# A change to a kernel

A Trainium2 kernel in Tile. Each change is traced through the code before it is run; then its result is given, and at the end why.

## The inputs

From the reference program:

~~~python
D_MODEL = 1024
BATCH = 1
SEQ = 512
DEPTH = 1
DEC_BATCH = 8
DEC_SEQ = 4
PAST_LEN = 512
PAGE_SIZE = 128
N_HEADS = 16
HEAD_DIM = D_MODEL // N_HEADS
N_KV_HEADS = 4
GROUP = N_HEADS // N_KV_HEADS
KV_WIDTH = N_KV_HEADS * HEAD_DIM
L_CMP = 32
L_SLC = 64
N_SEL = 16
WINDOW = 512
N_BRANCH = 3
CMP_HIDDEN = 2 * HEAD_DIM
C_CONV = D_MODEL // 2
CONV_W = 31
D_FFN = -(-(8 * D_MODEL) // (3 * 256)) * 256
Q_WIDTH = N_HEADS * HEAD_DIM
N_IN = Q_WIDTH + 6 * KV_WIDTH + N_HEADS * N_BRANCH + 2 * C_CONV + 2 * D_MODEL
SPLITS = (Q_WIDTH,
          Q_WIDTH + 6 * KV_WIDTH,
          Q_WIDTH + 6 * KV_WIDTH + N_HEADS * N_BRANCH,
          Q_WIDTH + 6 * KV_WIDTH + N_HEADS * N_BRANCH + 2 * C_CONV)
ATTN_SCALE = HEAD_DIM ** -0.5
SLC_Q_BLOCK = 64
WIN_Q_BLOCK = 128
EPS = 1e-6
FORCE_BONUS = 1e4
NEG_SCORE = -1e9
kernel_name = 'nsa_conformer_hybrid_step'
_drawn_inputs = setup_inputs
def setup_inputs(seed: int = 0) -> dict:
    key = jax.random.key(seed)
    ks = jax.random.split(key, 24)
    def nrm(k, shape, scale=1.0):
        return jax.random.normal(k, shape, jnp.float32) * scale
    n_pages = PAST_LEN // PAGE_SIZE
    n_used = DEC_BATCH * n_pages
    n_pool = n_used + (n_used + 3) // 4
    wb = min(WINDOW, PAST_LEN)
    page_table = jax.random.permutation(ks[5], n_pool)[:n_used].reshape(DEC_BATCH, n_pages).astype(jnp.int32)
    return {
        'x_prompt': nrm(ks[0], (BATCH, SEQ, D_MODEL)),
        'x_sample': nrm(ks[1], (DEC_BATCH, DEC_SEQ, D_MODEL)),
        'cache_kv': nrm(ks[2], (DEPTH, n_pool, PAGE_SIZE, 4, N_KV_HEADS, HEAD_DIM)),
        'state_win': nrm(ks[3], (DEPTH, DEC_BATCH, wb, 2, N_KV_HEADS, HEAD_DIM)),
        'state_conv': nrm(ks[4], (DEPTH, DEC_BATCH, CONV_W - 1, C_CONV), 0.5),
        'page_table': page_table,
        'c_prompt': nrm(ks[6], (BATCH, D_MODEL)),
        'c_sample': nrm(ks[7], (DEC_BATCH, D_MODEL)),
        'w_ada': nrm(ks[8], (DEPTH, D_MODEL, 6 * D_MODEL), 0.5 * D_MODEL ** -0.5),
        'b_ada': nrm(ks[9], (DEPTH, 6 * D_MODEL), 0.01),
        'norm_gain': 1.0 + nrm(ks[10], (DEPTH, 4, D_MODEL), 0.02),
        'w_in': nrm(ks[11], (DEPTH, D_MODEL, N_IN), D_MODEL ** -0.5),
        'w_cmp1': nrm(ks[12], (DEPTH, 2, L_CMP * HEAD_DIM, CMP_HIDDEN), (L_CMP * HEAD_DIM) ** -0.5),
        'b_cmp1': nrm(ks[13], (DEPTH, 2, CMP_HIDDEN), 0.01),
        'w_cmp2': nrm(ks[14], (DEPTH, 2, CMP_HIDDEN, HEAD_DIM), CMP_HIDDEN ** -0.5),
        'w_dw': nrm(ks[15], (DEPTH, CONV_W, C_CONV), CONV_W ** -0.5),
        'b_dw': nrm(ks[16], (DEPTH, C_CONV), 0.01),
        'ln_conv_g': 1.0 + nrm(ks[17], (DEPTH, C_CONV), 0.02),
        'ln_conv_b': nrm(ks[18], (DEPTH, C_CONV), 0.01),
        'w_pw2': nrm(ks[19], (DEPTH, C_CONV, D_MODEL), C_CONV ** -0.5),
        'w_out': nrm(ks[20], (DEPTH, D_MODEL, D_MODEL), D_MODEL ** -0.5),
        'w_ffn_in': nrm(ks[21], (DEPTH, D_MODEL, 2 * D_FFN), D_MODEL ** -0.5),
        'w_ffn_out': nrm(ks[22], (DEPTH, D_FFN, D_MODEL), D_FFN ** -0.5),
    }
def setup_inputs(seed=0):
    import zlib
    import numpy as np
    out = dict(_drawn_inputs(seed))
    spreads = {}
    factors = {'b_ada': 3.577,
     'norm_gain': 2.695,
     'b_cmp1': 8.0,
     'b_dw': 8.0,
     'ln_conv_g': 8.0,
     'ln_conv_b': 8.0}
    for name, (base, spread) in spreads.items():
        noise = np.random.default_rng([zlib.crc32(name.encode()), seed]).standard_normal(out[name].shape)
        drawn = base * np.exp(spread * noise) if base else spread * noise
        out[name] = jnp.asarray(drawn.astype(out[name].dtype))
    for name, factor in factors.items():
        out[name] = (out[name] * factor).astype(out[name].dtype)
    return out
~~~

## The kernel

This version passes the check below. Parts that the changes do not touch are left out, as marked.

~~~python
import heapq
import math
from collections import deque
from contextlib import ExitStack
import concourse.bass as bass
import concourse.tile as tile
from concourse import mybir
from concourse._compat import with_exitstack
import concourse._compat as _compat
def _warn_once_fixed(msg, *args, **kwargs):
    pass
_compat.warn_once_per_call_stack = _warn_once_fixed
_compat.log.warn_once_per_call_stack = _warn_once_fixed
try:
    import concourse.bass as _b
    _b.log.warn_once_per_call_stack = _warn_once_fixed
except Exception:
    pass
F32 = mybir.dt.float32
F32R = mybir.dt.float32r
I32 = mybir.dt.int32
AF = mybir.ActivationFunctionType
OP = mybir.AluOpType
AX = mybir.AxisListType
PSUM = bass.MemoryType.PSUM
T = 544
HT = 272
TP = 512
NS = 32
NEG = -1e30
EPS = 1e-6
C_ID, C_ONE, C_TRI, C_MC, C_MN, C_MW, C_PC, C_MT, C_MB, C_END = 0, 128, 256, 384, 448, 704, 708, 710, 714, 716
V_BADA, V_G, V_DW, V_BDW, V_LG, V_LB, V_B1, V_W2, V_END = 0, 48, 80, 204, 208, 212, 216, 218, 346
STREAM = [("ada", i, k) for i in range(3) for k in range(8)]
# ... lines 35 to 37 left out
FIRST = {}
for _n, _e in enumerate(STREAM):
    FIRST.setdefault(_e[0] + str(_e[1]), _n)
FO_K = ((0, 8), (8, 8), (16, 6))
NG = 3
TA = 234.464
GL = (75.197, 71.425, 76.887, 69.607)
def at(g, x):
    t = TA + 14 + sum(GL[:g])
    return t + x * GL[g] / 10 if x <= 10 else t + GL[g] + (x - 10) * 6.4
TO = at(3, 10.345)
NF = 12
KEEP = at(3, 12) + 0.1
KEPT = (5, 6, 7)
LN = 164
XT = 50
TS = TO + 48 + 6 * NF
SLOT = 1.51
TG = TS + SLOT * (7 * (22 - NF // 2) + 2)
def fo_entry(ft, kg):
    return (ft // 4 * 3 + kg) * 4 + ft % 4
# ... lines 59 to 82 left out
RING = _plan()
WHEN = {e[1:]: e[0] for e in RING}
KV_ORDER = [0, 1, 2, 4, 3, 5]
@with_exitstack
def body(ctx, tc, xT, cT, cst, sel, vecs, b1row, wall, w1, pool_rows, kwin, vwin, convst, ptab,
# ... lines 88 to 91 left out
    def ev(t, f, *a):
        count[0] += 1
        heapq.heappush(heap, (t, count[0], f, a))
    def spawn(t, gen):
        def step():
            try:
                n = next(gen)
            except StopIteration:
                return
            assert n >= t
            ev(n, step)
        ev(t, step)
    def run_until(t):
        while heap and heap[0][0] < t:
            _, _, f, a = heapq.heappop(heap)
            f(*a)
    def run():
        while heap:
            _, _, f, a = heapq.heappop(heap)
            f(*a)
    cons = ctx.enter_context(tc.tile_pool(name="cons", bufs=1))
    wp = ctx.enter_context(tc.tile_pool(name="wp", bufs=1))
    ps = ctx.enter_context(tc.tile_pool(name="ps", bufs=1, space=PSUM))
    def P_mm():
        return ps.tile([128, 512], F32, name="mm", tag="mm", bufs=2)
    def P_big():
        return ps.tile([128, 2, 512], F32, name="big", tag="big", bufs=2)
    def P_sc():
        return P_big()[:, 0]
    def P_pt():
        return ps.tile([128, 512], F32, name="pt", tag="pt", bufs=1)
    def P_pv():
        return ps.tile([128, 512], F32, name="pv", tag="pv", bufs=1)
    def mm(out, lhsT, rhs, start, stop, **more):
        pe.matmul(out, lhsT, rhs, start=start, stop=stop, **more)
    def hi(dst, src, scale=1.0):
        act.activation(dst, src, AF.Copy, scale=scale)
    def lo(dst, src, h, eng=None):
        (eng or dve).tensor_sub(dst, src, h.bitcast(F32))
    mid = ExitStack()
    m2p = mid.enter_context(tc.tile_pool(name="m2p", bufs=1, side="right"))
    ho = ExitStack()
    hp = ho.enter_context(tc.tile_pool(name="hp", bufs=1, side="right"))
    cs_raw = hp.tile([128, 8, 9], F32, name="cs_raw")
    nc.sync.dma_start(cs_raw, cT.rearrange("p (k b) -> p k b", k=8))
    c = cons.tile([128, C_END], F32, name="c")
    vc = cons.tile([128, V_END], F32, name="vc")
    ident = c[:, C_ID:C_ID + 128]
    ones = c[:, C_ONE:C_ONE + 128]
    epst = cons.tile([128, 3], F32, name="epst")
    dve.memset(epst[:, 0:1], EPS * 1024)
    dve.memset(epst[:, 1:2], EPS * 512)
    NB = 3
    def is_raw(j):
        _, kind, n = RING[j]
        return kind in ("ada", "qs", "sf") or kind == "glu" and n < NG
# ... lines 148 to 164 left out
    def load_more(end=len(RING)):
        while rst["load"] < end:
            j = rst["load"]
            _, kind, n = RING[j]
            own = kind == "ada" and 15 < n < 32 and n % 2
            pl, tag, bufs = (xr, "xraw", 1) if own else (wp, "wraw", NB)
            if j < 4 + NG and j % 3:
                pl, tag, bufs = late_pools["araw"], "araw", 5
            if kind == "sf" and (n - NF) % 4 == 3:
                pl, tag, bufs = late_pools["sraw"], "sraw", 1
            if out[tag] == bufs:
                break
            out[tag] += 1
            rst["load"] = j + 1
            src, k = entry(j)
            raw = pl.tile([128, 1024], F32, name=tag, tag=tag, bufs=bufs)
            if j == 6 + NG:
                load_w1()
            nc.sync.dma_start(raw[:, :k], src)
            raws[j] = raw, k, tag
    def raw_done(*tags):
        for tag in tags:
            out[tag] -= 1
        load_more()
    def split_upto(i):
        while rst["split"] <= min(i, len(RING) - 1):
# ... lines 191 to 197 left out
            h, l = ((kp if own else wp).tile([128, 1024], F32R, name=w, tag=w, bufs=3 if own else 2) for w in ("wh", "wl"))
# ... lines 199 to 204 left out
    def take(kind, n):
        i = rst["use"]
        rst["use"] = i + 1
        assert RING[i][1:] == (kind, n), (RING[i], kind, n)
        if is_raw(i):
            return raws.pop(i)[::2]
        split_upto(i)
        j = i + 1
        while j < len(RING) and is_raw(j):
            j += 1
        if j - i <= NB - 1:
            split_upto(j)
        load_more()
        return splits.pop(i)
    def when(kind, n):
        return WHEN[kind, n]
    def zmm(psl, w, rh, rl, k0, nk, sl, start, stop):
        h, l = w
        for k in range(nk):
            mm(psl, h[:, k, :], rh[:, k0 + k, sl], start and k == 0, False)
            mm(psl, h[:, k, :], rl[:, k0 + k, sl], False, False)
        for k in range(nk):
            mm(psl, l[:, k, :], rh[:, k0 + k, sl], False, stop and k == nk - 1)
    def zhalf(kind, w, hf, rh, rl, nk, evac):
        p = P_mm()
        zmm(p[:, :HT], w, rh, rl, 0, nk, slice(hf * HT, hf * HT + HT), True, True)
        evac(p[:, :HT], hf)
    def ztile(kind, n, rh, rl, nk, evac):
        t = when(kind, n)
        def first():
            w = take(kind, n)
            zhalf(kind, w, 0, rh, rl, nk, evac)
            ev(t + 0.358 * nk, zhalf, kind, w, 1, rh, rl, nk, evac)
        ev(t, first)
    cs = hp.tile([128, 8, 32], F32, name="cs")
    dve.memset(cs, 0.0)
    adaT = cons.tile([128, 6, 8, 9], F32, name="adaT")
    ada_ps = {}
    selq = cons.tile([128, 32], F32, name="selq")
    seqs = selq[:, 0:9]
    def ada_product(p, k, raw):
        for q in range(4):
            mm(p[32 * q:32 * q + 32, 0:256], cs[:, k], raw[:, q * 256:q * 256 + 256], k == 0, k == 7)
    def ada_quarters(p):
        z = hp.tile([128, 256], F32, name="adaz", tag="adaz", bufs=2)
        act.activation(z, p[:, 0:256], AF.Copy)
        return z
    def ada_turned(z):
        p = P_pt()
        for a in range(2):
            ins = pe.transpose(p[:, a * 128:a * 128 + 128], z[:, a * 128:a * 128 + 128], ident).ins
        return ins, p[:, 0:256].rearrange("p (a q s) -> p a q s", a=2, q=4)[:, :, :, 0:9]
    def ada_bias(part):
        return vc[:, V_BADA + 8 * part:V_BADA + 8 * part + 8].rearrange("p (q a) -> p a q", a=2)
    def ada_first(qt, p, z):
        ins = pe.transpose(p[:, 128:256], z, ident).ins
        t = p[:, 128:256].rearrange("p (part a s) -> p part a s", part=2, a=2)[:, :, :, 0:9]
        bias = vc[:, V_BADA:V_BADA + 16].rearrange("p (part k) -> p part k", part=2)[:, :, 2 * qt:2 * qt + 2, None]
        dve.tensor_add(adaT[:, 0:2, 2 * qt:2 * qt + 2], t, bias.to_broadcast([128, 2, 2, 9]))
        return ins
    def ada_part(part, bank):
        def step(k):
            raw, tag = take("ada", 8 * part + k)
            if k == 0:
                ada_ps[part] = bank()
            ada_product(ada_ps[part], k, raw)
            raw_done(tag)
            split_upto(rst["use"])
            if k == 7:
                z = ada_quarters(ada_ps.pop(part))
                ev(when("ada", 8 * part + 7) + 4.968, turn, z)
        def turn(z):
            dve.tensor_add(adaT[:, part].rearrange("p (q a) b -> p a q b", a=2), ada_turned(z)[1],
                           ada_bias(part)[:, :, :, None].to_broadcast([128, 2, 4, 9]))
        for k in range(8):
            ev(when("ada", 8 * part + k), step, k)
    gains = vc[:, V_G:V_G + 32].rearrange("p (n k) -> p n k", n=4)
    def modulation(dst, part, gi, plus1):
        gb = gains[:, gi, :, None].to_broadcast([128, 8, 9])
        if plus1:
            dve.scalar_tensor_tensor(dst, adaT[:, part], 1.0, gb, op0=OP.add, op1=OP.mult)
        else:
            dve.tensor_mul(dst, adaT[:, part], gb)
    hS = hp.tile([128, 8, NS], F32, name="hS")
    hh = hp.tile([128, 8, T], F32R, name="hh", tag="hh")
    hl = hp.tile([128, 8, T], F32R, name="hl", tag="hl")
    RC = (0, 96, 176)
    def rstd_from(accs, dst, n_feat, tiles):
        nh = len(tiles)
        p = tiles[0]()
        for m, a in enumerate(accs):
            for j in range(3 * nh):
                o = j // 3 * HT + RC[j % 3]
                mm(p[0:96, j:j + 1], a[:, o:o + 96], ones[:, 0:1], m == 0 and j == 0,
                   m == len(accs) - 1 and j == 3 * nh - 1)
        r = cons.tile([96, 6], F32, name="rsT", tag="rsT", bufs=2)[:, :3 * nh]
        act.activation(r, p[0:96, 0:3 * nh], AF.Sqrt, bias=epst[0:96, 0:1] if n_feat == 1024 else epst[0:96, 1:2])
        dve.reciprocal(r, r)
        for h in range(nh):
            p = tiles[h]()
            for j, o in enumerate(RC):
                mm(p[:, o:o + 96], r[:, 3 * h + j:3 * h + j + 1].to_broadcast([96, 128]), ident[0:96, 0:96], True, True)
            if dst is None:
                return p[:, :HT]
            d = dst[h]
            act.activation(d, p[:, :HT], AF.Copy) if h == 0 else dve.tensor_copy(d, p[:, :HT])
    def norm_rows(pl, k, hf, x, rs, A, S, dst_h, dst_l, keep=None):
        n = HT if hf == 0 else HT - NS
        sl = slice(hf * HT, hf * HT + HT)
        xk, rk = x[:, sl], rs if keep is None else rs[:, sl]
        xn = pl.tile([128, HT], F32, name="xn", tag="xn", bufs=3)
        s = S[:, k, 0:1]
        dve.scalar_tensor_tensor(xn[:, :n], xk[:, :n], A[:, k, 0:1], rk[:, :n], op0=OP.mult, op1=OP.mult)
        h, l = dst_h[:, k, sl], dst_l[:, k, sl]
        act.activation(h[:, :n], xn[:, :n], AF.Identity, bias=s)
        dve.scalar_tensor_tensor(l[:, :n], xn[:, :n], s, h[:, :n].bitcast(F32), op0=OP.add, op1=OP.subtract)
    def norm_samples(pl, k0, x, rs, A, S, dst_h, dst_l, v=None):
        k1 = k0 + 4
        v = pl.tile([128, 4, NS], F32, name="xs", tag="xn", bufs=3) if v is None else v
        v4 = v.rearrange("p k (b t) -> p k b t", t=4)
        dve.tensor_mul(v, x[:, k0:k1, TP:], rs[:, None].to_broadcast([128, 4, NS]))
        dve.tensor_mul(v4, v4, A[:, k0:k1, 1:9, None].to_broadcast([128, 4, 8, 4]))
        dve.tensor_add(v4, v4, S[:, k0:k1, 1:9, None].to_broadcast([128, 4, 8, 4]))
        hi(dst_h[:, k0:k1, TP:], v)
        lo(dst_l[:, k0:k1, TP:], v, dst_h[:, k0:k1, TP:])
    A0 = cons.tile([128, 8, 9], F32, name="A0")
    idx = hp.tile([128, 32], I32, name="idx")
    pti = hp.tile([128, 32], I32, name="pti")
    ptf = hp.tile([128, 32], F32, name="ptf")
# ... lines 334 to 336 left out
    NPG = pages_.shape[0]
    SPE = mybir.EngineType.SP
    def gather(X, bq, pages=range(8)):
        for pg in pages:
            col = bq * 8 + pg
            page = nc.values_load(pti[0:1, col:col + 1], engines=[SPE], min_val=0, max_val=NPG - 1,
                                  skip_runtime_bounds_check_because="a page table holds pages of the pool")
            ins = nc.sync.dma_start(X[:, pg], pages_[bass.ds(page, 1), :, 0:512].rearrange("n r e -> (n r) e"))
        return ins.ins
    cx = ExitStack()
    xp = cx.enter_context(tc.tile_pool(name="xp", bufs=1))
    w1t, Xs, gelu = [], [], {}
    w2 = vc[:, V_W2:V_W2 + 128].rearrange("p (k d) -> p k d", k=2)
    def load_w1():
        for kd in range(2):
            t_ = xp.tile([128, 2048], F32, name="w1t", tag="w1t%d" % kd)
            nc.sync.dma_start(t_, w1[:, kd])
            w1t.append(t_.rearrange("p (l m) -> p l m", m=128))
    def load_pages(bq, pages=range(8)):
        if pages[0] == 0:
            Xs.append((m2p, xp)[bq % 2].tile([128, 8, 512], F32, name="X", tag=("m2", "X1")[bq % 2]))
        return gather(Xs[bq], bq, pages)
    h1k = xp.tile([128, 4, 8, 16], F32, name="h1k")
    h1v = xp.tile([128, 4, 2, 4, 32], F32, name="h1v")
# ... lines 361 to 374 left out
    with tc.tile_pool(name="p0", bufs=1) as p0:
        late_pools["araw"] = p0
        x0 = p0.tile([128, 8, T], F32, name="x0")
# ... lines 378 to 382 left out
        first = [xp.tile([128, 4, 1024], F32, name="first", tag="X1"), m2p.tile([128, 4, 1024], F32, name="first", tag="m2")]
        first = [first[n // 4][:, n % 4] for n in range(8)]
        load_more(1)
        for n in range(8):
            if n == 4:
                load_more(NG)
            if n == 2:
                nc.sync.dma_start(vc, vecs)
            nc.sync.dma_start(first[n], wall[n // 2][:, (n % 2) * 1024:(n % 2) * 1024 + 1024])
        load_more()
        nc.sync.dma_start(c[:, C_TRI:], cst[:, C_TRI:])
        act.activation(cs[:, :, 0:9], cs_raw, AF.Silu)
        act.activation(epst[:, 2:3], cs[:, 0, 0:1], AF.Sqrt, bias=epst[:, 0:1], scale=0.0)
        pool.memset(h1v, 0.0)
        acc = p0.tile([128, T], F32, name="acc")
        READY = (0, 1, 3)
        wt = hl[:, 7, 0:128].bitcast(F32)
        dve.memset(wt, 1.0)
        pw = P_big()[:, 0]
        def warm(n, src, dst=pw):
            for _ in range(n):
                mm(dst[:, 0:src.shape[1]], wt, src, True, True)
        warm(18, wt)
        for k in range(8):
            sq = acc if k == 0 else p0.tile([128, T], F32, name="sq", tag="sq", bufs=2)
# ... lines 408 to 412 left out
        lng = cons.tile([128, 4], F32, name="lng")
        dve.tensor_add(selq, ident[:, 0:32], ident[:, 32:64])
        for q in (64, 96):
            dve.tensor_add(selq, selq, ident[:, q:q + 32])
        w0s = []
        def gated(f):
            h = p0.tile([128, 8, 128], F32R, name="w0h", tag="w0h", bufs=NG)
            l = p0.tile([128, 8, 128], F32R, name="w0l", tag="w0l", bufs=NG)
            w0s.append((h, l))
            raw, tag = take("glu", f)
            raw = raw.rearrange("p (k m) -> p k m", k=8)
            hi(h, raw)
            lo(l, raw, h)
            raw_done(tag)
        gated(0)
        second = xp.tile([128, 4, 1024], F32, name="second", tag="X1")
        cond, zs = {}, {}
        def cond_tile(qt, j):
            if j == 0:
                cond[qt] = (P_pt, P_pv)[qt % 2]()
            n = 4 * qt + j
            raw, tag = (first[n], None) if qt < 2 else take("ada", n) if qt == 2 else (second[:, j], None)
            for i in range(2):
                for q in range(4):
                    o = 512 * i + 128 * q
                    ins = pe.matmul(cond[qt][32 * q:32 * q + 32, 0:128], cs[:, 2 * j + i], raw[:, o:o + 128],
                                    start=j == 0 and i == 0, stop=j == 3 and i == 1).ins
            if qt == 0 and j < 3:
                warm(2, raw[:, 0:128])
            if tag:
                raw_done(tag)
            if qt == 0 and j == 3:
                for m in range(4):
                    nc.sync.dma_start(second[:, m], wall[6 + m // 2][:, (m % 2) * 1024:(m % 2) * 1024 + 1024])
            if qt == 3 and j == 0:
                load_pages(0)
            if qt == 3 and j == 3:
                load_pages(1)
            return ins
        def cond_copy(qt):
            z = hp.tile([128, 128], F32, name="adaz", tag="adaz", bufs=2)
            act.activation(z, cond[qt][:, 0:128], AF.Copy)
            return z
        def cond_end(qt, z):
            ins = ada_first(qt, cond[qt], z)
            if qt == 0:
                warm(5, z)
            r = slice(2 * qt, 2 * qt + 2)
            dve.scalar_tensor_tensor(A0[:, r], adaT[:, 1, r], 1.0, gains[:, 0, r, None].to_broadcast([128, 2, 9]),
                                     op0=OP.add, op1=OP.mult)
            return ins
        last = sq
        rs = p0.tile([128, T], F32, name="rs", tag="sq", bufs=2)
# ... lines 466 to 468 left out
        for k in range(2):
            done = dve.tensor_mul(x0[:, k], x0[:, k], rs).ins
        with tc.issue_after(done):
            dve.tensor_scalar(lng, vc[:, V_LG:V_LG + 4], math.sqrt(512.0), None, op0=OP.mult)
            dve.tensor_copy(ptf, pti)
# ... lines 474 to 476 left out
        z = cond_copy(0)
        gated(1)
        cond_end(0, z)
        b0, b1_ = P_big(), P_big()
        gl = [[P_mm(), P_mm()], [b0[:, 0], b0[:, 1]], [b1_[:, 0], b1_[:, 1]]]
        def rows(k):
            a, sh = A0[:, k, 0:1], adaT[:, 0, k, 0:1]
            xt = p0.tile([128, TP], F32, name="xt", tag="xt", bufs=2)
            dve.tensor_scalar(xt, x0[:, k, 0:TP], a, sh, op0=OP.mult, op1=OP.add)
            for sl in (slice(0, HT), slice(HT, TP)):
                act.activation(hh[:, k, sl], x0[:, k, sl], AF.Identity, bias=sh, scale=a)
                ins = dve.tensor_sub(hl[:, k, sl], xt[:, sl], hh[:, k, sl].bitcast(F32)).ins
            return ins
        def samples(k):
            r = slice(k, k + 2)
            v = hS[:, r]
            v4 = v.rearrange("p k (b t) -> p k b t", t=4)
            dve.tensor_mul(v4, x0[:, r, TP:].rearrange("p k (b t) -> p k b t", t=4),
                           A0[:, r, 1:9, None].to_broadcast([128, 2, 8, 4]))
            dve.tensor_add(v4, v4, adaT[:, 0, r, 1:9, None].to_broadcast([128, 2, 8, 4]))
            hi(hh[:, r, TP:], v)
            lo(hl[:, r, TP:], v, hh[:, r, TP:])
        def opened(k, parts=range(3)):
            order = [(part, f) for part in parts for f in range(NG)]
            if k == 0:
                order = [(part, f) for f in range(NG) for part in (0, 2, 1)]
            for part, f in order:
                for hf in range(2):
                    sl = slice(hf * HT, hf * HT + HT)
                    w, r = w0s[f][part == 1], (hl if part == 2 else hh)
                    ins = pe.matmul(gl[f][hf][:, :HT], w[:, k], r[:, k, sl], start=k == 0 and part == 0,
                                    stop=k == 7 and part == 2).ins
            return ins
        for k in range(8):
            done = rows(k)
            if k == 0:
                gated(2)
            if k < 6:
                with tc.issue_after(done):
                    dve.tensor_mul(x0[:, k + 2], x0[:, k + 2], rs)
            if k % 2 == 0:
                samples(k)
            if k < 6 and k % 2:
                for j in range(4):
                    last = cond_tile(k // 2 + 1, j)
                z = cond_copy(k // 2 + 1)
                with tc.issue_after(last):
                    last = opened(k, (0,))
                with tc.issue_after(last):
                    last = cond_end(k // 2 + 1, z)
                with tc.issue_after(last):
                    opened(k, (1, 2))
            else:
                opened(k)
        split_upto(rst["use"])
    QB = hp.tile([128, 512], F32, name="QB", tag="QB").rearrange("p (r b h j t) -> p r b h j t", r=2, b=8, h=2, j=4)
    pool.memset(QB, 0.0)
    gaS = hp.tile([128, 8, NS], F32, name="gaS")
    KCS = hp.tile([128, 2, 8, 16], F32, name="KCS")
    VCS = hp.tile([128, 512], F32, name="VCS", tag="VCS").rearrange("p (a e) -> p a e", a=2)
    zo = ExitStack()
    zp = zo.enter_context(tc.tile_pool(name="zp", bufs=1, side="right"))
    K = zp.tile([128, 2, 2, T], F32, name="K")
    V = zp.tile([128, 4, 2, 256], F32, name="V")
    Vn = zp.tile([128, 2, 256], F32, name="Vn")
    pool.memset(Vn, 0.0)
    gates = zp.tile([128, 4, 48], F32, name="gates")
    gA = zp.tile([128, 8], F32, name="gA")
    gC = zp.tile([128, 4], F32, name="gC")
    KCB = zp.tile([128, 2, 4, 160], F32R, name="KCB")
    VC = zp.tile([128, 4, 64], F32, name="VC")
    P1 = ExitStack()
    cp = P1.enter_context(tc.tile_pool(name="cp", bufs=1))
    xr = cp
    hist = cp.tile([128, 4, 30 + TP], F32, name="hist", tag="hist")
    hst = cp.tile([128, 4, 8, 34], F32, name="hst")
    cy = cp.tile([128, 4, T], F32, name="cy")
    dve.memset(hist[:, :, 0:30], 0.0)
    for ct in range(4):
        nc.gpsimd.dma_start(hst[:, ct, :, 0:30], convst[:, ct])
    def half_sigmoid(dst, src):
        act.activation(dst, src, AF.Tanh, scale=0.5)
    def glu(ct):
        at_ = cp.tile([128, T], F32, name="at", tag="at", bufs=2)
        def ev_a(p, hf):
            act.activation(at_[:, hf * HT:hf * HT + HT], p, AF.Copy, scale=0.5)
        def ev_b(p, hf):
            sg = cp.tile([128, HT], F32, name="sg", tag="sg", bufs=2)
            half_sigmoid(sg, p)
            a = at_[:, hf * HT:hf * HT + HT]
            if hf == 0:
                dve.scalar_tensor_tensor(hist[:, ct, 30:30 + HT], sg, 1.0, a, op0=OP.add, op1=OP.mult)
            else:
                n = HT - NS
                dve.scalar_tensor_tensor(hist[:, ct, 30 + HT:], sg[:, :n], 1.0, a[:, :n], op0=OP.add, op1=OP.mult)
                dve.scalar_tensor_tensor(hst[:, ct, :, 30:34], sg[:, n:].rearrange("p (b t) -> p b t", t=4), 1.0,
                                         a[:, n:].rearrange("p (b t) -> p b t", t=4), op0=OP.add, op1=OP.mult)
        for n, e in ((2 * ct, ev_a), (2 * ct + 1, ev_b)):
            if n < NG:
                for hf in range(2):
                    e(gl[n][hf][:, :HT], hf)
            else:
                ztile("glu", n, hh, hl, 8, e)
    dw = vc[:, V_DW:V_DW + 124].rearrange("p (c k) -> p c k", c=4)
    def conv(ct, t, step):
        y = cy[:, ct, :TP]
        ys = cy[:, ct, TP:].rearrange("p (b t) -> p b t", t=4)
        b = vc[:, V_BDW + ct:V_BDW + ct + 1]
        hs0 = hst[:, ct, :, 0:4]
        win = bass.AP(tensor=hs0.tensor, offset=hs0.offset, ap=[hs0.ap[0], [34, 8], [1, 4], [1, 31]])
        pr_ = cp.tile([128, 8, 4, 31], F32, name="cpr", tag="cpr", bufs=1)
        pool.tensor_mul(pr_, win, dw[:, ct, None, None, :].to_broadcast([128, 8, 4, 31]))
        dve.tensor_reduce(ys, pr_, axis=AX.X, op=OP.add)
        dve.tensor_scalar(ys, ys, b, None, op0=OP.add)
        for k in range(31):
            yield t + step * k
            w = dw[:, ct, k:k + 1]
            if k == 0:
                dve.tensor_scalar(y, hist[:, ct, 0:TP], w, b, op0=OP.mult, op1=OP.add)
            else:
                dve.scalar_tensor_tensor(y, hist[:, ct, k:k + TP], w, y, op0=OP.mult, op1=OP.add)
    def layer_norm(t):
# ... lines 599 to 601 left out
        acc = cp.tile([128, T], F32, name="lacc", tag="cpr", bufs=1)
        rs = [cp.tile([128, HT], F32, name="lrs", tag="sg", bufs=2) for hf in range(2)]
# ... lines 604 to 606 left out
        for hf in range(2):
            sl = slice(hf * HT, hf * HT + HT)
            p = P_pt()
            mm(p[:, :HT], ones, acc[:, sl], True, True)
            act.activation(rs[hf], p[:, :HT], AF.Copy, scale=1.0 / 512)
        yield t + 5.524
        for ct in range(4):
# ... lines 614 to 618 left out
            else:
                sq = cp.tile([128, T], F32, name="lsq", tag="at", bufs=2)
# ... lines 621 to 625 left out
        cyh = cp.tile([128, 4, T], F32R, name="cyh", tag="hist")
        cyl = xp.tile([128, 4, T], F32R, name="cyl", tag="w1t0")
        cyhl.extend((cyh, cyl))
        for ct in range(4):
# ... lines 630 to 633 left out
            hi(cyh[:, ct], cy[:, ct])
            lo(cyl[:, ct], cy[:, ct], cyh[:, ct])
    def compress_sample(pl, t, step):
        for bq in range(2, 4):
# ... lines 638 to 654 left out
    def kv_tile(n, kd, pr):
        t = when("kv", n)
        if kd in (2, 4):
            r = kd // 2 - 1
            def ev_k(p, hf):
                act.activation(K[:, r, pr, hf * HT:hf * HT + HT], p, AF.Copy)
            ztile("kv", n, hh, hl, 8, ev_k)
            ev(t + 9.66, lambda: nc.scalar.dma_start(o_kv[:, 2 * kd + pr], K[:, r, pr]))
            return
        def alloc():
            zts[kd, pr] = cp.tile([128, T], F32, name="zt", tag="zt", bufs=4)
        def ev_z(p, hf):
            act.activation(zts[kd, pr][:, hf * HT:hf * HT + HT], p, AF.Copy)
        ev(t, alloc)
        ztile("kv", n, hh, hl, 8, ev_z)
        def rest():
            z = zts[kd, pr]
            nc.scalar.dma_start(o_kv[:, 2 * kd + pr], z)
            if kd in (3, 5):
                r = (kd - 3) // 2
                p = P_sc()
                for kt in range(4):
                    pe.transpose(p[:, kt * 128:kt * 128 + 128], z[:, kt * 128:kt * 128 + 128], ident)
                act.activation(V[:, :, r, pr * 128:pr * 128 + 128], p.rearrange("p (k e) -> p k e", k=4), AF.Copy)
                p2 = P_sc()
                pe.transpose(p2[0:32, 0:128], z[:, TP:], ident)
                act.activation(Vn[0:32, r, pr * 128:pr * 128 + 128], p2[0:32, 0:128], AF.Copy)
        ev(t + 10.799, rest)
    def compress_prompt(t):
        yield t - 11.816
        Xc = xp.tile([128, 2, 4, 256], F32, name="Xc", tag="X1")
        b1 = cp.tile([1, 256], F32, name="b1")
# ... lines 687 to 704 left out
        h1 = cp.tile([128, 128], F32, name="h1")
# ... lines 706 to 709 left out
        h1T = cp.tile([128, 2, 4, 16], F32, name="h1T")
        dve.tensor_copy(h1T.rearrange("p a g b -> p (a g b)"), p[:, 0:128])
        h1r = cp.tile([128, 4, 8, 16], F32, name="h1r", tag="at", bufs=2)
# ... lines 713 to 717 left out
        kcb = cp.tile([128, 4, 160], F32, name="kcb", tag="cpr", bufs=1)
# ... lines 719 to 728 left out
    def gate_tile():
        t = when("g", 0)
        selt = cp.tile([48, 2, 128], F32, name="selt")
        nc.gpsimd.dma_start(selt.rearrange("p s r -> p (s r)"), sel)
        zg = cp.tile([48, T], F32, name="zg", tag="at", bufs=2)
        def ev_g(p, hf):
            act.activation(zg[:, hf * HT:hf * HT + HT], p[0:48], AF.Copy)
# ... lines 736 to 748 left out
        gm = cp.tile([128, 2, 8, 4], F32, name="gm")
# ... lines 750 to 752 left out
        gC2 = cp.tile([128, 8], F32, name="gC2")
# ... lines 754 to 759 left out
    def q_sample(f):
        g, jj = divmod(f, 2)
        h2, pr = g % 2, g // 2
        raw, tag = take("qs", f)
        raw = raw.rearrange("p (k m) -> p k m", m=128)
# ... lines 765 to 770 left out
        z = hp.tile([128, 128], F32, name="qz", tag="adaz", bufs=2)
        act.activation(z, p[:, 0:128], AF.Copy)
        def rest():
            p = P_pt()
            mm(p[:, 0:32], z, selq, True, True)
            for jp in range(2):
                src = p[64 * jp:64 * jp + 64, 0:32].rearrange("p (b t) -> p b t", t=4)
                act.activation(QB[64 * h2:64 * h2 + 64, pr, :, h2, 2 * jj + jp, :], src, AF.Copy, scale=0.125)
        ev(when("qs", f) + 1.919, rest)
    QS, KHL = {}, {}
    def q_tile(f):
        w = take("q", f)
        p = P_mm()
        zmm(p, w, hh, hl, 0, 8, slice(0, TP), True, True)
        QS[f] = ap_.tile([128, 2, TP], F32R, name="QS", tag="QS", bufs=3)
        hi(QS[f][:, 0], p, scale=0.125)
        dve.scalar_tensor_tensor(QS[f][:, 1], p, 0.125, QS[f][:, 0].bitcast(F32), op0=OP.mult, op1=OP.subtract)
    def pw2_tile(ft):
        def ev_p(p, hf):
            act.activation(m2h[0][:, ft, hf * HT:hf * HT + HT], p, AF.Copy, scale=0.5)
        t = when("pw2", ft)
        def first():
            w = take("pw2", ft)
            zhalf("pw2", w, 0, cyhl[0], cyhl[1], 4, ev_p)
            ev(t + -2.062, zhalf, "pw2", w, 1, cyhl[0], cyhl[1], 4, ev_p)
        ev(t, first)
    for ct in range(4):
        glu(ct)
    for ct in range(4):
# ... lines 800 to 814 left out
    def half_big():
        if not ada_b2:
            ada_b2.append(P_big())
            return ada_b2[0][:, 0]
        return ada_b2[0][:, 1]
    for part in (2, 3):
# ... lines 821 to 825 left out
    def alloc_m2():
        m2h.append(m2p.tile([128, 8, T], F32, name="m2", tag="m2"))
# ... lines 828 to 837 left out
    ap_ = P2.enter_context(tc.tile_pool(name="ap", bufs=1))
    sp = P2.enter_context(tc.tile_pool(name="sp", bufs=1))
    NBK = 10
    PB = ap_.tile([128, NBK, 512], F32, name="PB")
    oS = sp.tile([128, 8, NS], F32, name="oS")
    O, SNT = {}, {}
    hmask = ap_.tile([128, 4], F32, name="hmask")
    pool.memset(hmask, 0.0)
    SN2 = [ap_.tile([128, 5, 4, 16], F32, name="sn%d" % n) for n in range(2)]
# ... lines 847 to 849 left out
    def gb_tile(f):
        def ev_gb(p, hf):
            sg = ap_.tile([128, 2, 136], F32, name="sg", tag="sg", bufs=2).rearrange("p a n -> p (a n)")
            half_sigmoid(sg, p)
            d = m2[:, f, hf * HT:hf * HT + HT]
            dve.scalar_tensor_tensor(d, sg, 1.0, d, op0=OP.add, op1=OP.mult)
        ztile("gb", f, hh, hl, 8, ev_gb)
    def ga_tile(f):
        g, jj = divmod(f, 2)
        def ev_ga(p, hf):
            n = HT if hf == 0 else HT - NS
            sg = ap_.tile([128, 2, 136], F32, name="sg", tag="sg", bufs=2).rearrange("p a n -> p (a n)")
            half_sigmoid(sg, p)
            if hf == 1:
                pool.tensor_scalar(gaS[:, f], sg[:, n:], 1.0, None, op0=OP.add)
            o = O[g][:, jj, hf * HT:hf * HT + n]
            dve.scalar_tensor_tensor(o, sg[:, :n], 1.0, o, op0=OP.add, op1=OP.mult)
            d = m2[:, f, hf * HT:hf * HT + n]
            pool.tensor_add(d, d, o)
        def ev_last(p, hf):
            n = HT if hf == 0 else HT - NS
            half_sigmoid(sgl()[:, jj, hf * HT:hf * HT + n], p[:, :n])
            if hf == 1:
                act.activation(gaS[:, f], p[:, n:], AF.Tanh, scale=0.5)
                pool.tensor_scalar(gaS[:, f], gaS[:, f], 1.0, None, op0=OP.add)
        ztile("ga", f, hh, hl, 8, ev_ga if g < 3 else ev_last)
    sgls = []
    def sgl():
        if not sgls:
            sgls.append(ap_.tile([128, 2, TP], F32, name="sgl", tag="QS", bufs=3))
        return sgls[0]
    def compressed(g, t):
# ... lines 882 to 887 left out
        sT = ap_.tile([128, TP], F32, name="sT", tag="PC", bufs=1)
# ... lines 889 to 897 left out
        m_ = ap_.tile([128, 4, 4], F32, name="m_", tag="m_", bufs=2)
# ... lines 899 to 909 left out
    def split_keys(g):
        h2, pr = g % 2, g // 2
        src = K[64 * h2:64 * h2 + 64, :, pr, 0:TP]
        kh = ap_.tile([128, 2, TP], F32R, name="KH", tag="KH", bufs=1)
        kl = ap_.tile([128, 2, TP], F32R, name="KL", tag="KL", bufs=1)
        for a in (h2, 1 - h2):
            hi(kh[64 * a:64 * a + 64], src)
        for a in range(2):
            lo(kl[64 * a:64 * a + 64], src, kh[64 * h2:64 * h2 + 64])
        KHL[g] = kh, kl
    BLOCKS = ((4, 5), (6, 8), (0, 3), (6, 0))
    def unit(g, i, t, dq, dp):
# ... lines 922 to 924 left out
        mx = ap_.tile([128, 2, 2, 4], F32, name="mx", tag="mx", bufs=3)
        P = [PB[:, a:a + i + 1] for a in BLOCKS[i]]
# ... lines 927 to 956 left out
        def values(lhsT, pts, start, stop):
            m = pts.rearrange("p (a b n) -> p b a n", a=2, b=2)
            for jp in range(2):
                mm(pv[64 * jp:64 * jp + 64, 0:256].rearrange("p (a n) -> p a n", a=2), lhsT, m[:, jp], start, stop)
        steps = [(r, kt) for r in range(2) for kt in range(i + 1)]
        nb = (i + 2) // 2
        for b in range(nb):
            yield t + dq + (b + 0.141) * dp / nb
            bursts = []
            for m in range(2 * b, min(2 * b + 2, i + 1)):
                two = steps[2 * m:2 * m + 2]
                p = P_big()
                s = ap_.tile([128, 2, TP], F32, name="pT", tag="pT", bufs=2)
# ... lines 970 to 975 left out
            if b == nb - 1:
                p = P_pt()
                pe.transpose(p[:, 0:128], SNT[g][:, i:i + 2].rearrange("p a j b -> p (a j b)"), ident)
                PC = ap_.tile([128, 4, 128], F32, name="PC", tag="PC", bufs=1)
# ... lines 980 to 986 left out
        if g == 3:
            blk = slice(i * 128, i * 128 + 128)
            o = ap_.tile([128, 2, 136], F32, name="sg", tag="sg", bufs=2)[:, :, 0:128]
# ... lines 990 to 993 left out
        if i == 0:
            O[g] = ap_.tile([128, 2, TP], F32, name="O", tag="O", bufs=2)
        act.activation(O[g][:, :, i * 128:i * 128 + 128], pv[:, 0:256].rearrange("p (a n) -> p a n", a=2), AF.Copy)
    def attn(g):
        ev(at(g, 0.173) + -0.36, split_keys, g)
        spawn(at(g, 0.082), compressed(g, at(g, 0.15)))
        def units():
            for i in range(4):
                t, e, v = (at(g, x) for x in ((0, 1), (1, 3), (3, 6), (6, 10))[i] + (((1, 3, 6, 10)[i] + 2),))
                t += 0.02
                spawn(t, unit(g, i, t, e - t, v - e))
        ev(at(g, 0) + 5.914, units)
    def sample_attn(t0, step):
        pr_ = sp.tile([128, 640], F32, name="spr")
# ... lines 1008 to 1010 left out
        def load(b):
            ks = sp.tile([128, 4, 512], F32, name="ks", tag="ks", bufs=1)
            for pg in range(4):
                pool.indirect_dma_start(out=ks[:, pg], out_offset=None, in_=rows2,
                                        in_offset=bass.IndirectOffsetOnAxis(ap=idx[:, 4 * b + pg:4 * b + pg + 1],
                                                                            axis=0))
            kw = sp.tile([128, 2, 512], F32, name="kw", tag="kw", bufs=1)
            act.dma_start(kw, kwin[b])
            act.dma_start(o_wk[b], kw)
            tl[b] = ks, kw
        load(0)
        KN = sp.tile([128, 4, 128], F32, name="KN", tag="os_", bufs=1)[:, 0].rearrange("p (a r n) -> p a r n", a=2, r=2)
# ... lines 1023 to 1030 left out
        s = sp.tile([128, 4, 16], F32, name="cs_")
        pcp = sp.tile([128, 4, 32], F32, name="pcp", tag="sPN", bufs=1)
        m_ = sp.tile([128, 4], F32, name="cm_")
# ... lines 1034 to 1045 left out
        PCT = sp.tile([128, 4, 128], F32, name="PCT")
# ... lines 1047 to 1058 left out
        SN = sp.tile([128, 8, 32], F32, name="SN")
        dve.tensor_add(SN.rearrange("p b n -> p (b n)"), p[:, 0:256], c[:, C_MN:C_MN + 256])
        snm = sp.tile([128, 8], F32, name="snm")
# ... lines 1062 to 1064 left out
        for b in range(8):
# ... lines 1066 to 1077 left out
            vw = sp.tile([128, 4, 256], F32, name="vw", tag="kw", bufs=1)
# ... lines 1079 to 1081 left out
            mx = sp.tile([128, 4], F32, name="smx", tag="smx", bufs=2)
# ... lines 1083 to 1094 left out
            PT = sp.tile([128, 512], F32, name="sPT", tag="sPT", bufs=1)
            act.activation(PT, p[:, 0], AF.Copy)
            PN = sp.tile([128, 128], F32, name="sPN", tag="sPN", bufs=1)
# ... lines 1098 to 1112 left out
            if bh == 0:
                os_ = sp.tile([128, 4, 128], F32, name="os_", tag="os_", bufs=1)
# ... lines 1115 to 1117 left out
            if bh == 3:
# ... lines 1119 to 1122 left out
                ot = sp.tile([128, 4, 128], F32, name="ot", tag="sPT", bufs=1)
# ... lines 1124 to 1134 left out
    for part in (4, 5):
# ... lines 1136 to 1143 left out
    def sample_merge():
        pool.tensor_mul(oS, oS, gaS)
        pool.tensor_add(m2[:, :, TP:], m2[:, :, TP:], oS)
    ev(at(3, 6.215), sample_merge)
    M = []
    def split_rows(k0, k1, hf):
        if not M:
            M.extend((hp.tile([128, 8, T], F32R, name="mh", tag="hh"), hp.tile([128, 8, T], F32R, name="ml", tag="hl")))
        sl = slice(hf * HT, hf * HT + HT)
        hi(M[0][:, k0:k1, sl], m2[:, k0:k1, sl])
        lo(M[1][:, k0:k1, sl], m2[:, k0:k1, sl], M[0][:, k0:k1, sl])
# ... lines 1155 to 1159 left out
    NP = (HT, HT - NS)
# ... lines 1161 to 1177 left out
    def out_tile(hf, ft, first, last):
        if hf == 0:
            w = take("out0", ft)
            if ft in KEPT:
                kept[ft] = w
        else:
            w = kept[ft] if ft in KEPT else take("out1", ft)
        zhalf("out", w, hf, M[0], M[1], 8, lambda p, hf: y_evac(p[:, :HT], hf, ft, G1, first, last))
    def first_rows():
        yst[0] = (m2[:, :, 0:HT], [hp.tile([128, 512], F32, name="ya0", tag="QB")[:, :HT]],
                  lambda: hp.tile([128, 512], F32, name="ysq0", tag="VCS")[:, :HT])
# ... lines 1189 to 1194 left out
    yp = ctx.enter_context(tc.tile_pool(name="yp", bufs=1))
    x1 = yp.tile([128, 8, T], F32, name="x1", tag="x1")
    dp = ctx.enter_context(tc.tile_pool(name="dp", bufs=1, space=bass.MemoryType.DRAM))
    xd = dp.tile([128, 8, T], F32, name="xd")
    def load_x(k):
        nc.sync.dma_start(x1[:, k:k + 2], xT.rearrange("p (k t) -> p k t", k=8)[:, k:k + 2])
    for k in range(0, 8, 2):
        ev(TO + 5.248 + 1.92 * k, load_x, k)
    A2 = yp.tile([128, 8, 9], F32, name="A2")
    G3 = yp.tile([128, 8, 9], F32, name="G3")
# ... lines 1205 to 1207 left out
    h2p = ctx.enter_context(tc.tile_pool(name="h2p", bufs=1))
    h2h = h2p.tile([128, 8, T], F32R, name="h2h", tag="h2h")
    h2l = h2p.tile([128, 8, T], F32R, name="h2l", tag="h2l")
    def ysq():
        return yp.tile([128, HT], F32, name="ysq", tag="ysq", bufs=2)
    def add_rows(y, x, rs, k, n):
        dve.tensor_mul(y[:, k:k + n], y[:, k:k + n], rs[:, None].to_broadcast([128, n, HT]))
        dve.tensor_add(x[:, k:k + n], x[:, k:k + n], y[:, k:k + n])
    def second_norm(hf, t, step):
# ... lines 1217 to 1220 left out
        acc2 = yp.tile([128, HT], F32, name="ya2", tag="ya2", bufs=2)
# ... lines 1222 to 1237 left out
    def last_norm(hf, t, step):
        y, accs, _ = yst[hf]
        xh = x2[:, :, hf * HT:hf * HT + HT]
        yield t
        rs = rstd_from(accs, None, 1024, (P_pt,))
        for k in range(0, 8, 2):
            yield t + 4.446 + k * step
            add_rows(y, xh, rs, k, 2)
            for m in (k, k + 1):
                (nc.sync if m % 2 or hf == 0 else act).dma_start(o_y[:, m, hf * HT:hf * HT + HT], xh[:, m])
    def half_tile(kind, n, hf, rh, rl, evac):
        def step():
            zhalf(kind, take(kind, n), hf, rh, rl, 8, evac)
        ev(when(kind, n), step)
    ko = ExitStack()
    kp = ko.enter_context(tc.tile_pool(name="kp", bufs=1, side="right"))
    for n, (k0, k1) in enumerate(((0, 2), (2, 4), (4, 6), (6, 8))):
        ev(KEEP + 0.02 * n, split_rows, k0, k1, 1)
    def second_rows():
        yst[1] = (m2[:, :, HT:], [yp.tile([128, HT], F32, name="ya1")], ysq)
# ... lines 1258 to 1265 left out
    ua = ctx.enter_context(tc.tile_pool(name="ua", bufs=1))
    uh[0] = ua.tile([128, 22, HT], F32R, name="uh0")
    ul[0] = ua.tile([128, 22, HT], F32R, name="ul0")
    fp = ctx.enter_context(tc.tile_pool(name="fp", bufs=1))
    late_pools["sraw"] = fp
    if True:
        sas = {}
        def ev_a(p, hf, f):
            sas[f, hf] = yp.tile([128, HT], F32, name="sa", tag="sa", bufs=2)
            act.activation(sas[f, hf], p, AF.Silu)
        def ev_b(p, hf, f):
            sl = slice(hf * HT, hf * HT + HT)
            sa = sas.pop((f, hf))
            dve.tensor_mul(sa, sa, p)
            hi(uh[hf][:, f], sa)
            lo(ul[hf][:, f], sa, uh[hf][:, f])
        def fi(n):
            return lambda p, hf: (ev_a, ev_b)[n % 2](p, hf, n // 2)
# ... lines 1284 to 1287 left out
    up = ctx.enter_context(tc.tile_pool(name="up", bufs=1, side="right"))
    uh[1] = up.tile([128, 22, HT], F32R, name="uh1")
    ul[1] = up.tile([128, 22, HT], F32R, name="ul1")
# ... lines 1291 to 1299 left out
    def small(tag, bufs):
        return yp.tile([128, HT], F32, name=tag, tag=tag, bufs=bufs)
    def sums(t, step):
        yield t
        sf = yp.tile([128, 16, HT], F32R, name="sf", tag="x1")
        forms["S1"], forms["S2"] = (sf[:, 0:4], sf[:, 4:8]), (sf[:, 8:12], sf[:, 12:16])
        st = fp.tile([128, 4, HT], F32, name="st")
        def put(name, v, k):
            h, l = forms[name]
            hi(h[:, k:k + 2], v)
            lo(l[:, k:k + 2], v, h[:, k:k + 2])
        def less(a, k, v):
            dve.tensor_sub(v, a[0][:, k:k + 2].bitcast(F32), v)
            dve.tensor_add(v, v, a[1][:, k:k + 2].bitcast(F32))
        def difference(v, a, b, rows):
            dve.tensor_sub(v, a[0][:, rows].bitcast(F32), b[0][:, rows].bitcast(F32))
            dve.tensor_add(v, v, a[1][:, rows].bitcast(F32))
            dve.tensor_sub(v, v, b[1][:, rows].bitcast(F32))
# ... lines 1318 to 1333 left out
        forms["S4"] = fp.tile([128, 4, HT], F32R, name="s4h"), fp.tile([128, 4, HT], F32R, name="s4l")
        for k in (0, 2):
            put("S4", st[:, k:k + 2], k)
    def last_sum():
        for k, v in enumerate(s3):
            hi(S3[0][:, k], v)
            lo(S3[1][:, k], v, S3[0][:, k])
# ... lines 1341 to 1344 left out
    order = []
# ... lines 1346 to 1348 left out
    raw, split, bank, keep = {}, {}, {}, {}
    one, two = slice(0, 512), slice(512, 1024)
    def form(i):
# ... lines 1352 to 1365 left out
        w = wp.tile([128, 1024], F32R, name=("wh", "wl")[i % 2], tag=("wh", "wl")[i % 2], bufs=2)
# ... lines 1367 to 1378 left out
        if m == "M3":
            raw_done(raw[f][3])
    def gated(v, s, hf, f):
        dve.tensor_mul(v, v, s)
        hi(uh[hf][:, f], v)
        lo(ul[hf][:, f], v, uh[hf][:, f])
    def seed(b, f, src, scale):
        bank[b, f] = {"Q": P_pv, "N": P_pt, "R": P_sc}[b]()[:, :HT]
        act.activation(bank[b, f], src, AF.Copy, scale=scale)
# ... lines 1388 to 1436 left out
    y2 = h2p.tile([128, 2, 8, HT], F32, name="y2", tag="h2h")
    x2 = h2p.tile([128, 8, T], F32, name="x2", tag="h2l")
    nc.gpsimd.dma_start(x2, xd)
    for hf in range(2):
        yst[hf] = y2[:, hf], [yp.tile([128, HT], F32, name="ya2", tag="ya2", bufs=2)], ysq
    def fo_tile(hf, ft):
        p = P_mm()
        for kg, (k0, nk) in enumerate(FO_K):
            w = take("fo%d" % hf, fo_entry(ft, kg))
            zmm(p[:, :HT], w, uh[hf], ul[hf], k0, nk, slice(0, HT), kg == 0, kg == 2)
        y_evac(p[:, :HT], hf, ft, G3, ft == 0, ft == 7)
    for hf in range(2):
# ... lines 1449 to 1487 left out
    def cols(v, n):
        return np.asarray(v).reshape(n, 128).T
# ... lines 1490 to 1498 left out
    def ftiles(w, k=8):
        w = np.asarray(w)
        n = w.shape[1] // 128
        return w.reshape(k, 128, n, 128).transpose(2, 1, 0, 3)
    def chunks(ft, per):
        n, p, k, m = ft.shape
        out = ft.reshape(n // per, per, p, k * m).transpose(0, 2, 1, 3).reshape(n // per, p, per * k * m)
        if out.shape[2] < 2048:
            out = np.concatenate([out, np.zeros((n // per, p, 2048 - out.shape[2]), f)], 2)
        return out
    def pairs(a, b):
        return np.stack([a, b], 1).reshape(-1, *a.shape[1:])
# ... lines 1511 to 1561 left out
_OUTS = [("y", (128, 8, T)), ("kv", (128, 12, T)), ("conv", (128, 4, 30)), ("convs", (128, 4, 8, 34)),
# ... lines 1563 to 1578 left out
def kernel(**inputs):
# ... lines 1580 to 1586 left out
    for name, a in _layouts({k: _np.asarray(v) for k, v in inputs.items()}).items():
        a = _np.ascontiguousarray(a)
        arrays[f"in_{name}_dram"] = a
        args.append(nc.dram_tensor(f"in_{name}_dram", a.shape, _mybir.dt.from_np(a.dtype), kind="ExternalInput").ap())
    for name, shape in _OUTS:
        args.append(nc.dram_tensor(f"out_{name}_dram", shape, F32, kind="ExternalOutput").ap())
# ... lines 1593 to 1597 left out
~~~

## The check

Each version is built for the chip and then run in the instruction-level simulator with its race detector on. The run must end, and the outputs must be finite and agree with the reference within bounds. A version can fail by a data race, a semaphore race, a deadlock, NaN or inf, wrong values, a read of memory that it has not written, or a refusal by the build. The simulator fills memory that was never written with NaN and refuses most reads of bytes that still belong to an earlier tile. Tile gives a tile its slot at its first write; tiles of one tag take their slots in the order in which the code first writes them, while other ready work may be reordered; a deadlock over slots is found when the kernel is built.

## Change 1, to the kernel above

~~~diff
--- before.py
+++ after.py
@@ -422,9 +422,11 @@
             raw, tag = take("glu", f)
             raw = raw.rearrange("p (k m) -> p k m", k=8)
             hi(h, raw)
-            lo(l, raw, h)
-            raw_done(tag)
-        gated(0)
+            def rest():
+                lo(l, raw, h)
+                raw_done(tag)
+            return rest
+        gated(0)()
         second = xp.tile([128, 4, 1024], F32, name="second", tag="X1")
         cond, zs = {}, {}
         def cond_tile(qt, j):
@@ -475,7 +477,7 @@
         for j in range(4):
             cond_tile(0, j)
         z = cond_copy(0)
-        gated(1)
+        low = [gated(1)]
         cond_end(0, z)
         b0, b1_ = P_big(), P_big()
         gl = [[P_mm(), P_mm()], [b0[:, 0], b0[:, 1]], [b1_[:, 0], b1_[:, 1]]]
@@ -497,20 +499,24 @@
             hi(hh[:, r, TP:], v)
             lo(hl[:, r, TP:], v, hh[:, r, TP:])
         def opened(k, parts=range(3)):
-            order = [(part, f) for part in parts for f in range(NG)]
+            order = [(part, f, hf) for part in parts for f in range(NG) for hf in range(2)]
             if k == 0:
-                order = [(part, f) for f in range(NG) for part in (0, 2, 1)]
-            for part, f in order:
-                for hf in range(2):
-                    sl = slice(hf * HT, hf * HT + HT)
-                    w, r = w0s[f][part == 1], (hl if part == 2 else hh)
-                    ins = pe.matmul(gl[f][hf][:, :HT], w[:, k], r[:, k, sl], start=k == 0 and part == 0,
-                                    stop=k == 7 and part == 2).ins
+                order = [(part, f, hf) for part in (0, 2) for hf in range(2) for f in range(2)]
+                order += [(1, f, hf) for f in range(2) for hf in range(2)]
+                order += [(part, 2, hf) for part in (0, 2, 1) for hf in range(2)]
+            for part, f, hf in order:
+                sl = slice(hf * HT, hf * HT + HT)
+                w, r = w0s[f][part == 1], (hl if part == 2 else hh)
+                ins = pe.matmul(gl[f][hf][:, :HT], w[:, k], r[:, k, sl], start=k == 0 and part == 0,
+                                stop=k == 7 and part == 2).ins
             return ins
         for k in range(8):
             done = rows(k)
             if k == 0:
-                gated(2)
+                low.append(gated(2))
+            if k < 2:
+                with tc.issue_after(done):
+                    low[k]()
             if k < 6:
                 with tc.issue_after(done):
                     dve.tensor_mul(x0[:, k + 2], x0[:, k + 2], rs)
~~~

### Trace

1. Hunks in order.
   - `gated(f)` now emits `take`, `hi(h, raw)` and returns `rest`, which holds `lo(l, raw, h)` and `raw_done(tag)`. It touches tags `w0h` and `w0l` (bufs=NG=3), the raw tiles, and the counters `out[tag]`. `gated(0)()` runs both halves at once.
   - `gated(1)` becomes `low = [gated(1)]`: only the high half is emitted there.
   - `opened` gets a flat `(part, f, hf)` order, with a new order for k == 0. It touches the six PSUM accumulators `gl[f][hf]`, `w0s`, `hh`, `hl`.
   - In the k loop `gated(2)` is appended to `low`, and `low[k]()` runs for k < 2 under `tc.issue_after(done)`.

2. `gated(0)()`: does `rest` hold the right objects? `h`, `l`, `raw`, `tag` are locals of that call, and `raw` is already rearranged to `p k m` when `rest` runs. `lo` becomes `tensor_sub(l, raw, h.bitcast(F32))`, with shapes [128, 8, 128] on all three. The operands are those of the old line, so tile 0 is unchanged in content and position.

3. Raw buffers: can a later `raw_done` starve a load? `take("glu", 1)` and `take("glu", 2)` require `raws` to hold entries 1 and 2. `load_more` gives entries j < 4 + NG = 7 with j % 3 nonzero the tag `araw` with 5 buffers: j = 1, 2, 4, 5, four tiles. The rest, j = 0, 3, 6, use `wraw` with NB = 3. All seven fit before any release. Entries 1 and 2 are therefore loaded by the early `load_more()` calls, as long as the ring begins with the three glu entries, which `take`'s assertion checks (`_plan` is left out). After entry 0 is released, j = 7 goes to `wraw`. Releasing `araw` later holds back no `wraw` load, since the break tests `out["wraw"]`. No starvation shows.

4. The k == 0 order by hand. First comprehension: part 0 with hf 0 (f 0, 1), hf 1 (f 0, 1), then part 2 likewise: 8 matmuls. Second: part 1, f 0 and 1, both halves: 4. Third: f = 2, parts 0, 2, 1, both halves: 6. The total is 18 = 3 × 3 × 2, every triple once.
   Does the interleaving break an accumulation group? The accumulators are two `P_mm` tiles and the two 512-column fp32 halves of each `P_big`, so each of the six is one 2 KiB bank. The Trainium skill's PSUM page says that a starting matmul clears written-bits over its own bank and quadrants; separate banks do not disturb each other. Each accumulator gets part 0 first with `start=k == 0 and part == 0`. The stop flag at k == 7, part 2 is kept, and for k == 7 the order ends on part 2. This closes.

5. Later orders: for k odd below 6, `opened(k, (0,))` gives 6 matmuls, then `(1, 2)` gives 12. The set is the same as in the old nested loops, and `ins` is still bound to the last one. Closes.

6. `issue_after(done)` around `low[k]()`: could it form a cycle? `done` is the last DVE `tensor_sub` of `rows(k)`. The edge falls on instructions of that engine, here the `tensor_sub` of `lo`. The load that `raw_done` may trace goes on the SP queue and gets no edge. `rows(0)` needs `x0`, `A0`, `adaT`, and not the low weights, so the edge itself points backward only.

7. Who writes each low tile before its first read? The reads are `w0s[f][part == 1]` with part 1, so `w0s[f][1]`, the tile `l`, as the stationary operand `w[:, k]`.
   - f = 0: written by `gated(0)()` before the loop. Good.
   - f = 1: `low[0]` is `gated(1)`'s `rest`. At k = 0 the sequence is `rows(0)`, `low.append(gated(2))`, then `if k < 2: low[0]()`. Its `lo` is traced before `opened(0)`, so the read at k = 0 has a writer.
   - f = 2: `low[1]` is `gated(2)`'s `rest`. It is called where `low[k]()` has k = 1.

8. Does anything read tile f = 2's `l` before k = 1? At k = 0 the branch test `k < 6 and k % 2` is false, so `opened(0)` runs in full. Its last two matmuls come from `[(part, 2, hf) for part in (0, 2, 1) for hf in range(2)]`, with part = 1: `w = w0s[2][1]`, and `pe.matmul(gl[2][hf][:, :HT], w[:, 0], hh[:, 0, sl], ...)`. At that point the trace has `hi` for tile 2 only; `tensor_sub` into `l` has not been emitted. Could the scheduler move the write ahead? Tile derives dependencies from the order in which the accesses are traced, so the read comes first and the later `lo` must follow it as a write after a read. No earlier write puts bytes there: `w0l` has NG = 3 slots and three tiles, one per `gated` call, and the third tile's first write is the `lo` at k = 1. Nothing else names this tile.

9. Consequence: two matmuls per run, for hf 0 and 1, take 128 columns of weights from a tile with no writer. A tile gets its slot at its first write, so this tile has none when it is read, and its memory has never been written under this name. Even if the bytes were fetched, they would be NaN fill or another tile's data, and `gl[2]` would carry them into glu tile 2. For k = 1 and later the writes precede the reads: `low[1]()` runs before `opened(1, (0,))`.

10. Remaining places: `dve.tensor_mul(x0[:, k + 2], ...)` under `issue_after(done)` is unchanged and independent of the low weights. `cond_tile` takes ada entries 8 to 11 in ring order after glu 2. Nothing else is disturbed.

11. Weighing: the orders, banks, loads and edges close. One fault is certain on every schedule: at k = 0, f = 2, part 1 reads the low tile that `low[1]()` writes only at k = 1. It would be met as a read of memory not yet written. A build complaint over a tile without a slot, or NaN in an output, would be the same fault seen elsewhere. The forecast is the unwritten read.

Verdict before the run: it reads memory that it has not written, or goes out of bounds (chance of passing: 3 in 100).

### Result

The version read memory that it had not written, or went out of bounds.

~~~text
RuntimeError: Attempt to read data for sbuf tensor w0l_300 (id: 52) accessed memory that's uninitialized
~~~

## Trying a fix

Steps 8 and 9 found this fault: the message's `w0l_300`, id 52, is a tile of tag `w0l`, the one `low[1]()` should fill. A repair has to trace that write before `opened(0)`; calling both deferred halves at k == 0 keeps the new matmul order.

~~~diff
--- before.py
+++ after.py
@@ -515,7 +515,8 @@
             if k == 0:
                 low.append(gated(2))
-            if k < 2:
+            if k == 0:
                 with tc.issue_after(done):
-                    low[k]()
+                    low[0]()
+                    low[1]()
             if k < 6:
                 with tc.issue_after(done):
~~~

Both `lo` writes are now traced after `rows(0)` and before `opened(0)`, so every part 1 read has a writer. The two calls still release raw tiles in order 1, 2, and neither release is needed by `take("glu", 2)`. The three `w0l` slots hold three tiles. The remaining risk is a fault in left-out lines or in the reordered DVE queue; the edge to `done` points only backward, so that risk looks small. Chance of passing: 90 in 100.

The patched version passed the check.

The run confirms that with both deferred halves called at k == 0 every read has a writer and the check passes; the patched version was not run on a chip. The fault is cured. Given up is the deferral of tile 2's low half to k = 1, which the part 1 reads for f = 2 in `opened(0)` rule out. The other place to mend is `opened(0)`, whose two part 1 matmuls for f = 2 could follow `low[1]()` instead (not run). The try's sentence that a repair has to trace the write before `opened(0)` is therefore too strict: the write has only to precede those two reads.

## Why change 1 failed

The rule comes from the check and from Tile, which orders dependent accesses as they are traced: for most reads, a matmul's read of its weights among them, the bytes of a tile must be written, in traced order, before they are read. In the first kernel `gated(2)` held its `lo` and ran after `rows(0)`, ahead of `opened(0)`; that order protected the read of tile 2's low half.

A chip would be harmed: by the code the matmuls would take whatever bytes lay there as weights and add the product into `gl[2]`, which nothing later corrects (not run).

The trace in hindsight. Step 8 decided it, prepared by step 7. Recounts hold: 8 + 4 + 6 = 18 matmuls at k = 0, 6 + 12 at odd k below 6, two unwritten reads, four `araw` and three `wraw` tiles among the first seven entries. The version was built, and the simulator reported a read of uninitialized memory, which is step 11's forecast. Steps 3 and 10 lean on ring order from the left-out `_plan`, covered only by the assertion in `take`. The patched version passed with the new matmul order and the deferred `lo` of tile 1 in place, which agrees with steps 4 to 6.

To carry over. When a change splits a helper and defers one of its writes, check for each index that the deferred call is traced before the first read of the bytes it writes, the first loop trip included.
